# A change to a kernel

A Trainium2 kernel in raw Bass. Each change is traced through the code before it is run; then its result is given, and at the end why.

## The inputs

From the reference program:

~~~python
D_MODEL = 2048
BATCH = 1
SEQ = 256
DEPTH = 2
N_A_LAYERS = DEPTH // 2
N_B_LAYERS = DEPTH - N_A_LAYERS
RMS_EPS = 1e-6
L2_EPS = 1e-6
NEG_INF = -1e30
FORCE_SCORE = 1e4
GDN_QK_HEADS = 16
GDN_V_HEADS = 32
GDN_HEAD_DIM = 128
GDN_QK_DIM = GDN_QK_HEADS * GDN_HEAD_DIM
GDN_V_DIM = GDN_V_HEADS * GDN_HEAD_DIM
GDN_CONV_DIM = 2 * GDN_QK_DIM + GDN_V_DIM
GDN_CONV = 4
GDN_CHUNK = 64
GDN_IN_DIM = GDN_CONV_DIM + GDN_V_DIM + 2 * GDN_V_HEADS
NSA_HEADS = 16
NSA_KV_GROUPS = 4
NSA_HEADS_PER_GROUP = NSA_HEADS // NSA_KV_GROUPS
NSA_HEAD_DIM = 128
NSA_Q_DIM = NSA_HEADS * NSA_HEAD_DIM
NSA_IN_DIM = NSA_Q_DIM + 3 * NSA_HEADS
NSA_KV_DIM = 6 * NSA_KV_GROUPS * NSA_HEAD_DIM
CMP_BLOCK = 32
CMP_STRIDE = 16
CMP_HIDDEN = 256
SEL_BLOCK = 64
SEL_COUNT = 16
WINDOW = 512
Q_BLOCK = 128
SEL_RATIO = SEL_BLOCK // CMP_STRIDE
SEL_OVERLAP_W = (1.0, 2.0, 2.0, 2.0, 1.0)
FFN_HIDDEN = -(-8 * D_MODEL // (3 * 256)) * 256
kernel_name = "yoco_gdn_nsa_hybrid"
~~~

The reference program's inputs, by name, type and shape:

~~~text
x: float32 [1, 256, 2048]
mixer_norm_g: float32 [2, 2048]
ffn_norm_g: float32 [2, 2048]
ffn_w_gate_up: float32 [2, 2048, 11264]
ffn_w_down: float32 [2, 5632, 2048]
gdn_w_in: float32 [1, 2048, 12352]
gdn_conv_w: float32 [1, 4, 8192]
gdn_a_log: float32 [1, 32]
gdn_dt_bias: float32 [1, 32]
gdn_out_norm_g: float32 [1, 128]
gdn_w_out: float32 [1, 4096, 2048]
kv_norm_g: float32 [2048]
kv_w: float32 [2048, 3072]
cmp_pos: float32 [32, 128]
cmp_w1_k: float32 [4096, 256]
cmp_w2_k: float32 [256, 128]
cmp_w1_v: float32 [4096, 256]
cmp_w2_v: float32 [256, 128]
nsa_w_in: float32 [1, 2048, 2096]
nsa_w_out: float32 [1, 2048, 2048]
final_norm_g: float32 [2048]
~~~

## The kernel

This version passes the check below. Parts that the changes do not touch are left out, as marked.

~~~python
import concourse.bass as bass
from concourse import mybir
from contextlib import ExitStack
P = 128
SEQ, DM = 256, 2048
NT = SEQ // P
KT = DM // P
COLS = 512
CHK = 4
CHUNK = CHK * COLS
PIECE = CHUNK // 2
WS = 4
HEADS = 32
GROUPS = 8
FFN_H = 5632
FBLK = FFN_H // COLS
KVG = 4
CB = 15
CMPB = 32
EPS = 1e-6
RAWS = 4
LEVELS = 6
C_GDN = 16 * GROUPS
C_FFN = 12 * FBLK
C_KV, C_CMP, C_ATT = 24, 8, 32
B_FFN0 = C_GDN
B_KV = B_FFN0 + C_FFN
B_CMP = B_KV + C_KV
B_ATT = B_CMP + C_CMP
B_FFN1 = B_ATT + C_ATT
CHUNKS = B_FFN1 + C_FFN
# ... lines 32 to 34 left out
K_CD = K_D1 + 2 * P
K_CV = K_CD + NT * CB
K_SL = K_CV + NT * CB
K_EPS = K_SL + 16
K_NH = K_EPS + 1
K_END = K_NH + 8
A_CONV, A_GAIN = 0, GROUPS * 32
A_ALOG = A_GAIN + 5 * KT
A_DT = A_ALOG + HEADS
A_ONG = A_DT + HEADS
A_POS = A_ONG + P
A_END = A_POS + CMPB
GW = 36
AW = 28
PREP, SOLVE, OUT, ONCE = "prep", "solve", "out", "once"
GDN_PART = {0: "qk", 2: "v", 3: "z"}
GDN_ACC = {"qk": 0, "v": 0, "z": 1}
GDN_STEPS = [
    (7, "gates1", 0, ONCE),
    (0, "y0", 0, SOLVE), (1, "t0", 1, SOLVE), (1, "u0", 0, SOLVE),
    (2, "y1", 0, SOLVE), (3, "t1", 1, SOLVE), (3, "u1", 0, SOLVE),
    (4, "y2", 0, SOLVE), (5, "t2", 1, SOLVE), (5, "u2", 0, SOLVE),
    (6, "y3", 0, SOLVE), (7, "t3", 1, SOLVE), (7, "u3", 0, SOLVE),
    (12, "gates2", 0, ONCE),
    (8, "y4", 0, SOLVE), (9, "t4", 1, SOLVE), (9, "u4", 0, SOLVE), (9, "qk_t", 1, PREP),
    (10, "y5", 0, SOLVE), (10, "conv_qk0", None, PREP), (11, "t5", 1, SOLVE), (11, "u5", 0, SOLVE),
    (12, "nw", 1, SOLVE), (13, "ru", 0, SOLVE), (14, "v0", 1, SOLVE), (14, "conv_qk1", None, PREP),
    (15, "s", 0, SOLVE), (16, "ks", 1, SOLVE), (17, "v1", 0, SOLVE), (18, "o", 0, SOLVE), (19, "osum", None, SOLVE),
    (19, "factors", None, PREP), (20, "oscale", None, SOLVE), (20, "gb", 0, PREP), (21, "o_t", 1, SOLVE),
    (22, "silu_qk", None, PREP), (22, "squares", None, PREP), (23, "ss", 0, PREP), (25, "v_t", 1, PREP),
    (25, "k_t", 0, PREP), (26, "conv_v0", None, PREP), (27, "kkqk", 1, PREP), (27, "conv_v1", None, PREP),
    (29, "silu_v", None, PREP), (29, "lt", 1, PREP), (30, "at", 0, PREP), (31, "v_t2", 0, PREP)]
GDN_STEPS.sort(key=lambda e: e[0])
PROJ, ATT = "proj", "att"
ATT_STEPS = [
    (7, "gates", 0, ONCE),
    (0, "sc1a", 0, ATT), (0, "sc0a", 1, ATT), (2, "pt1a", 0, ATT), (2, "pt0a", 1, ATT), (4, "pva", 0, ATT),
    (5, "sc1b", 0, ATT), (5, "sc0b", 1, ATT), (7, "pt1b", 0, ATT), (7, "pt0b", 1, ATT), (9, "pvb", 0, ATT),
    (9, "scc", 1, ATT), (11, "ptc", 0, ATT), (13, "pvc", 1, ATT),
    (15, "o_t", 0, ATT), (15, "q_t", 1, PROJ)]
ATT_STEPS.sort(key=lambda e: e[0])
def steps_at(table, hs, which):
    return [(n, p, w) for h, n, p, w in table if h == hs and w in which]
# ... lines 78 to 94 left out
    def before(self, name, it):
        key = it if isinstance(it, int) and it in self.base else "body"
        pair, at = self.index[key][name]
        value = self.base[key][pair] + at
        return value if key != "body" else (it - self.lo) * self.per[pair] + value
    def after(self, name, it):
        return self.before(name, it) + 1
def gdn_uses(which):
    uses = []
    for hs in range(32):
        j = hs // 2
        if hs % 8 == 7 and j // 4 != 1 and PREP in which:
            part = GDN_PART[j // 4]
            uses.append((f"a{GDN_ACC[part]}", part))
        if hs % 2 and j // 4 == 1 and OUT in which:
            uses.append((f"a{(j + 1) % 2}", f"out{j - 4}"))
        uses += [(f"x{p}", n) for n, p, _ in steps_at(GDN_STEPS, hs, which) if p is not None]
    return uses
def ffn_uses(up, down):
    uses = [("a0", "gate"), ("a1", "up")] if up else []
    uses += [(f"a{k % 2}", f"down{k}") for k in range(4)] if down else []
    return uses + ([("x0", "hid_t")] if up else [])
def att_uses(which):
    uses = []
    for hs in range(16):
        if hs == 7 and PROJ in which:
            uses.append(("a0", "q"))
        if hs % 2 and hs >= 9 and OUT in which:
            uses.append((f"a{(hs // 2 + 1) % 2}", f"out{hs // 2 - 4}"))
        uses += [(f"x{p}", n) for n, p, _ in steps_at(ATT_STEPS, hs, which)]
    return uses
NORM_USES = [(f"x{r % 2}", f"norm{r}") for r in range(4)]
KV_USES = []
# ... lines 128 to 131 left out
CMP_USES = [("a0", "hid0"), ("a1", "hid1"), ("x0", "hid_t"), ("x1", "w2")]
ZERO = {"a0": 0, "a1": 0, "x0": 0, "x1": 0}
NORM0 = Phase(ZERO, {0: NORM_USES})
GDN = Phase(NORM0.end, {0: gdn_uses((PREP, ONCE)), 1: gdn_uses((PREP, SOLVE)), GROUPS: gdn_uses((SOLVE, OUT)),
# ... lines 136 to 139 left out
KV = Phase(NORM2.end, {0: KV_USES})
CMP = Phase(KV.end, {0: CMP_USES})
NORM3 = Phase(CMP.end, {0: NORM_USES})
ATTN = Phase(NORM3.end, {0: att_uses((PROJ, ONCE)), 1: att_uses((PROJ, ATT)), 4: att_uses((ATT, OUT)),
# ... lines 144 to 146 left out
class Chain:
    def __init__(self, eng, semaphore):
        self.eng, self.sem, self.n, self.seen = eng, semaphore, 0, 0
    def link(self, instruction):
        instruction.then_inc(self.sem, 1)
        self.n, self.seen = self.n + 1, self.seen + 1
        self.eng.wait_ge(self.sem, self.n)
    def loop(self, lo, hi, per, body):
        base = self.n
        with self.eng.Fori(lo, hi) as it:
            self.n, self.seen = (it - lo) * per + base, 0
            body(it)
            assert self.seen == per, (self.seen, per)
        self.n = base + (hi - lo) * per
def build(nc, stream, consts, params, tails, w2, gfin, x, out):
    f32, f32r = mybir.dt.float32, mybir.dt.float32r
    ALU, ACT, AX = mybir.AluOpType, mybir.ActivationFunctionType, mybir.AxisListType
    MUL, ADD, SUB = ALU.mult, ALU.add, ALU.subtract
    ds = bass.ds
    D_SC = float(P) ** -0.5
    ONE = dict(start=True, stop=True)
    ctx = ExitStack()
    def sb(name, shape, dt=f32):
        return ctx.enter_context(nc.sbuf_tensor(name, shape, dt))
    def sem(name):
        return ctx.enter_context(nc.semaphore(name))
    def psum(name):
        return ctx.enter_context(nc.psum_tensor(name, [P, NT * COLS], f32))
    with ctx:
        RAW = sb("RAW", [P, RAWS, CHUNK])
        W_HI, W_LO = (sb(n, [P, WS, PIECE], f32r) for n in ("W_HI", "W_LO"))
        X_HI, X_LO = (sb(n, [P, KT * SEQ], f32r) for n in ("X_HI", "X_LO"))
        A_HI, A_LO = (sb(n, [P, CHK * SEQ], f32r) for n in ("A_HI", "A_LO"))
        H = sb("H", [P, NT, DM])
        K, PRM = sb("K", [P, K_END]), sb("PRM", [P, A_END])
        GA, GP, CW, SM = sb("GA", [P, GROUPS * GW]), sb("GP", [P, GW]), sb("CW", [P, 32]), sb("SM", [P, 24])
        TR, UR, YR, NS0, NS1 = (sb(n, [P, 1024], f32r) for n in ("TR", "UR", "YR", "NS0", "NS1"))
        NS = [NS0, NS1]
        WORK = sb("WORK", [P, 13 * 1024 + 384])
        ACC = [psum(f"ACC{i}") for i in range(2)]
        SIDE = [psum(f"SIDE{i}") for i in range(2)]
        def w(off, n):
            return WORK[:, off:off + n]
        def tiles2(ap):
            return ap.rearrange("p (t n) -> p t n", t=NT)
        def units(ap, n=P):
            return ap.rearrange("p (u n) -> p u n", n=n)
        def each(cols, n=8, width=P):
            return cols.unsqueeze(2).broadcast_to([P, n, width])
        def every(at, n=8):
            return K[:, at:at + P].unsqueeze(1).broadcast_to([P, n, P])
        ident, tri, ones = K[:, K_ID:K_ID + P], K[:, K_TRI:K_TRI + P], K[:, K_ONE:K_ONE + P]
# ... lines 199 to 210 left out
        vS = [w(2624, 1024), w(3648, 1024)]
        b0 = 4672
        tkv, kvT = [w(b0, 1024), w(b0 + 1024, 1024)], [w(b0 + 2048, 1024), w(b0 + 3072, 1024)]
        XP, hc, hcT = w(b0 + 4096, 2048), w(b0 + 6144, 512), w(b0 + 6656, 256)
        w2s, tailraw2 = w(b0 + 7168, 512), w(b0 + 7680, KT * 48)
        qtok, qT, sm1, p1T, oacc, tmpo = [w(b0 + 1024 * i, 1024) for i in range(6)]
        sm0, p0T = w(b0 + 6144, 512), w(b0 + 6656, 512)
        pcT = WORK[0:CB, b0 + 7168:b0 + 8192]
        scc, scb, small = w(b0 + 8192, 120), w(b0 + 8320, 120), w(b0 + 8448, 64)
        gsig = w(b0 + 8512, 96)
        hn = tiles2(w(8 * 1024, NT * DM))
        gfs = w(2 * 1024, DM)
        (in_const, tail_in, w2_in, fin_in, pad_zero, hi_ready, lo_ready, w_used, x_hi, sumsq, rstd, tail_hi, tail_lo,
         gate_abs, gate_exp, gate_ea, gate_ln, gate_g, gate_cum, gate_fac, conv_done, silu_done, sq_done, rb_done,
         qkn_done, gp_ready, gbc_done, dif_done, exp_done, decay_ready, tu_ready, ns_ready, osq_done, osum_done,
         ors_done, o_scaled, zg_ready, act_hi, xp_done, xp_hi, xp_lo, mx_done, p_exp, sc_max, sc_exp, pc_ready,
         att_done, y_done, out_done, dve_chain, pool_chain) = (sem(n) for n in (
             "in_const tail_in w2_in fin_in pad_zero hi_ready lo_ready w_used x_hi sumsq rstd tail_hi tail_lo "
             "gate_abs gate_exp gate_ea gate_ln gate_g gate_cum gate_fac conv_done silu_done sq_done rb_done "
             "qkn_done gp_ready gbc_done dif_done exp_done decay_ready tu_ready ns_ready osq_done osum_done "
             "ors_done o_scaled zg_ready act_hi xp_done xp_hi xp_lo mx_done p_exp sc_max sc_exp pc_ready "
             "att_done y_done out_done dve_chain pool_chain").split())
        raw_full = [sem(f"raw_full{i}") for i in range(RAWS)]
        acc_out = [sem(f"acc_out{i}") for i in range(2)]
        side_full = [sem(f"side_full{i}") for i in range(2)]
        side_out = [sem(f"side_out{i}") for i in range(2)]
        def wait_past(eng, semaphore, n):
            if not (isinstance(n, int) and n == 0):
                eng.wait_ge(semaphore, n)
        def gdn_c(it, hs):
            if not isinstance(it, int):
                return it * 32 - 16
            return {0: 0, 1: 24, GROUPS: 32 * GROUPS - 24, GROUPS + 1: 32 * GROUPS - 16}[it] - (8 if it < 2 and hs >= 16 else 0)
        def ffn_c(base, it):
            return {0: 2 * base, FBLK: 2 * base + 24 * (FBLK - 1)}[it] if isinstance(it, int) else it * 24 + (2 * base - 8)
        def att_c(it):
            return 2 * B_ATT + {0: 0, 1: 8, 4: 40, 5: 48}[it] if isinstance(it, int) else it * 16 + (2 * B_ATT - 16)
        def gdn_which(it):
            some = {0: (PREP, ONCE), 1: (PREP, SOLVE), GROUPS: (SOLVE, OUT), GROUPS + 1: (OUT,)}
            return some[it] if isinstance(it, int) else (PREP, SOLVE, OUT)
        def gdn_section(j, which):
            return (OUT if j // 4 == 1 else PREP) in which
        def att_which(it):
            every_ = (PROJ, ATT, OUT)
            return {0: (PROJ, ONCE), 1: (PROJ, ATT), 4: (ATT, OUT), 5: (OUT,)}[it] if isinstance(it, int) else every_
        def raw_piece(h):
            return RAW[:, h // 2 % RAWS, h % 2 * PIECE:(h % 2 + 1) * PIECE]
        def products(pe, c, h, acc, hi, lo, first, last, base=0):
            pe.wait_ge(lo_ready, c + (h + 1))
            for q in range(2):
                for t in range(NT):
                    dst = ACC[acc][:, t * COLS:(t + 1) * COLS]
                    at = (base + 2 * (h % 2) + q) * SEQ + t * P
                    wh, wl = (b[:, h % WS, q * COLS:(q + 1) * COLS] for b in (W_HI, W_LO))
                    nc.tensor.matmul(dst, hi[:, at:at + P], wh, start=first and h % 2 == 0 and q == 0, stop=False)
                    nc.tensor.matmul(dst, hi[:, at:at + P], wl, start=False, stop=False)
                    m = nc.tensor.matmul(dst, lo[:, at:at + P], wh, start=False, stop=last and h % 2 == 1 and q == 1)
            m.then_inc(w_used, 1)
        def turn(pairs, p):
            for to, src in pairs:
                m = nc.tensor.transpose(SIDE[p][:, to:to + P], src, ident)
            m.then_inc(side_full[p], 1)
        def by_block(buf):
            return [((b * NT + t) * P, buf[:, t * COLS + b * P:t * COLS + (b + 1) * P])
                    for b in range(4) for t in range(NT)]
        def by_unit(buf):
            return [((hl * NT + t) * P, buf[:, (t * 4 + hl) * P:(t * 4 + hl + 1) * P])
                    for t in range(NT) for hl in range(4)]
        def norm_tensor(pe, norm, r, ready):
            wait_past(pe, side_out[r % 2], norm.before(f"norm{r}", 0))
            if ready:
                pe.wait_ge(acc_out[ready[0]], ready[1])
            turn([((q * NT + t) * P, H[:, t, (4 * r + q) * P:(4 * r + q + 1) * P]) for q in range(4)
                  for t in range(NT)], r % 2)
        def tail_tensor(pe, nth, n, width):
            wait_past(pe, side_out[0], n)
            pe.wait_ge(tail_lo, nth + 1)
            for t in range(NT):
                dst = SIDE[0][:, t * COLS:t * COLS + width]
                for kt in range(KT):
                    at = kt * SEQ + t * P
                    wh, wl = (b[:, kt * width:(kt + 1) * width] for b in (A_HI, A_LO))
                    nc.tensor.matmul(dst, X_HI[:, at:at + P], wh, start=kt == 0, stop=False)
                    nc.tensor.matmul(dst, X_HI[:, at:at + P], wl, start=False, stop=False)
                    m = nc.tensor.matmul(dst, X_LO[:, at:at + P], wh, start=False, stop=kt == KT - 1)
            m.then_inc(side_full[0], 1)
        def unit_products(p, lhs, rhs, n=8, at=0):
            for u in range(n):
                m = nc.tensor.matmul(SIDE[p][:, u * P:(u + 1) * P], lhs[:, at + u * P:at + (u + 1) * P],
                                     rhs[:, u * P:(u + 1) * P], **ONE)
            m.then_inc(side_full[p], 1)
        def gdn_step_tensor(pe, name, p, g, it):
# ... lines 303 to 363 left out
            elif name == "nw":
                pe.wait_ge(side_out[1], GDN.after("t5", it))
                unit_products(p, N, TR[:, :].bitcast(f32))
            elif name == "ru":
                pe.wait_ge(side_out[1], GDN.after("nw", it))
                unit_products(p, YR, UR)
            elif name == "v0":
                pe.wait_ge(side_out[0], GDN.after("ru", it))
                unit_products(p, UF, vb, 4)
            elif name == "s":
                pe.wait_ge(side_out[1], GDN.after("v0", it))
                unit_products(p, kd, E, 4)
            elif name == "ks":
# ... lines 377 to 392 left out
        def gdn_tensor(pe, it):
            which = gdn_which(it)
            for hs in range(32):
                j, half, c = hs // 2, hs % 2, gdn_c(it, hs)
                if j // 4 != 1 and PREP in which:
                    part, k = GDN_PART[j // 4], j % 4
                    acc = GDN_ACC[part]
                    if half == 0 and k == 0:
                        wait_past(pe, acc_out[acc], GDN.before(part, it))
                    if half == 0 and ONCE in which and j < 4:
                        pe.wait_ge(side_out[j % 2], NORM0.after(f"norm{j}", 0))
                    products(pe, c, hs, acc, X_HI, X_LO, k == 0, k == 3, 4 * k)
                if j // 4 == 1 and OUT in which:
                    acc = (j + 1) % 2
                    if half == 0:
                        pe.wait_ge(acc_out[acc], GDN.before(f"out{j - 4}", it))
                        if j == 4:
                            pe.wait_ge(side_out[1], GDN.after("o_t", it - 1))
                    products(pe, c, hs, acc, A_HI, A_LO, True, True)
                    if half and j > 4 and SOLVE not in which:
                        norm_tensor(pe, NORM1, j - 5, ((j - 5 + 1) % 2, GDN.after(f"out{j - 5}", it)))
                for name, p, w_ in steps_at(GDN_STEPS, hs, which):
                    gdn_step_tensor(pe, name, p, it - 1 if w_ == SOLVE else it, it)
            if which == (OUT,):
                norm_tensor(pe, NORM1, 3, (0, GDN.after("out3", it)))
        def ffn_tensor(pe, ph, base, norm, it, nxt):
            c = ffn_c(base, it)
            first = isinstance(it, int) and it == 0
            final_ = isinstance(it, int) and it == FBLK
            for k in range(12):
                if k < 8 and not final_:
                    if k % 4 == 0:
                        pe.wait_ge(acc_out[k // 4], ph.before("up" if k else "gate", it))
                    if first and k < 4:
                        pe.wait_ge(side_out[k % 2], norm.after(f"norm{k}", 0))
                    for half in range(2):
                        products(pe, c, 2 * k + half, k // 4, X_HI, X_LO, k % 4 == 0, k % 4 == 3, 4 * (k % 4))
                if k >= 8 and not first:
                    pe.wait_ge(acc_out[k % 2], ph.before(f"down{k - 8}", it))
                    if k == 8:
                        pe.wait_ge(side_out[0], ph.before("hid_t", it) if not final_ else ph.end["x0"])
                    for half in range(2):
                        products(pe, c, 2 * k + half, k % 2, A_HI, A_LO, True, True)
                    if final_ and nxt and k > 8:
                        norm_tensor(pe, nxt, k - 9, ((k - 9) % 2, ph.after(f"down{k - 9}", it)))
            if not final_:
                pe.wait_ge(side_out[0], ph.before("hid_t", it))
                pe.wait_ge(acc_out[1], ph.after("up", it))
                turn(by_block(hid), 0)
            elif nxt:
                norm_tensor(pe, nxt, 3, (1, ph.after("down3", it)))
# ... lines 444 to 456 left out
        def compress_tensor(pe):
            for kv in range(2):
                pe.wait_ge(xp_lo, kv + 1)
                pe.wait_ge(acc_out[kv], CMP.before(f"hid{kv}", 0))
                for k in range(8):
                    h = 8 * kv + k
                    pe.wait_ge(lo_ready, 2 * B_CMP + h + 1)
                    for q in range(4):
                        at = kv * 2048 + (4 * k + q) * 60
# ... lines 466 to 469 left out
                        m = nc.tensor.matmul(d, X_LO[:, at:at + P], wh, start=False, stop=k == 7 and q == 3)
                    m.then_inc(w_used, 1)
            for kv in range(2):
                pe.wait_ge(acc_out[kv], CMP.after(f"hid{kv}", 0))
# ... lines 474 to 479 left out
            pe.wait_ge(side_out[0], CMP.after("hid_t", 0))
            pe.wait_ge(w2_in, 16)
            for kt in range(2):
                nc.tensor.matmul(SIDE[1][:, 0:60], w2s[:, kt * P:(kt + 1) * P], hcT[:, kt * 64:kt * 64 + 60],
# ... lines 484 to 547 left out
        def att_tensor(pe, it):
# ... lines 549 to 568 left out
            if ATT not in which and OUT in which:
                norm_tensor(pe, NORM4, 3, (0, ATTN.after("out3", it)))
        def split_hi(act, c, h):
            if isinstance(c, int) and c + h >= 2 * CHUNKS:
                return
            act.wait_ge(raw_full[h // 2 % RAWS], c * 2 + 16 * (h // (2 * RAWS) + 1))
            if not (isinstance(c, int) and c + h < WS):
                act.wait_ge(w_used, c + (h + 1 - WS))
            nc.scalar.activation(W_HI[:, h % WS, :], raw_piece(h), ACT.Copy).then_inc(hi_ready, 1)
        def take_out(act, p, n, dst, src=None, func=ACT.Copy, **more):
            act.wait_ge(side_full[p], n)
            nc.scalar.activation(dst, SIDE[p][:, :] if src is None else src, func, **more).then_inc(side_out[p], 1)
        def stripe_out(acc, dst, scale, func=ACT.Copy):
            for t in range(NT):
                i = nc.scalar.activation(dst[:, t * COLS:(t + 1) * COLS], ACC[acc][:, t * COLS:(t + 1) * COLS], func,
                                         scale=scale[:, t:t + 1])
            i.then_inc(acc_out[acc], 1)
        def norm_scalar(act, norm, nth, r, gain):
            act.wait_ge(side_full[r % 2], norm.after(f"norm{r}", 0))
            for q in range(4):
                kt = 4 * r + q
                i = nc.scalar.activation(X_HI[:, kt * SEQ:(kt + 1) * SEQ], SIDE[r % 2][:, q * SEQ:(q + 1) * SEQ],
                                         ACT.Copy, scale=PRM[:, A_GAIN + gain * KT + kt:A_GAIN + gain * KT + kt + 1])
            i.then_inc(x_hi, 1)
        def squares(act, nth, ready, to):
            for p in range(2):
                if ready:
                    act.wait_ge(acc_out[p], ready[f"a{p}"])
            for t in range(NT):
                if t:
                    act.wait_ge(sumsq, 2 * nth + 1)
                nc.scalar.activation(to[t], H[:, t, :], ACT.Square, accum_out=sumsq_c[:, t:t + 1]).then_inc(sumsq, 1)
        def act_in_scalar(act, p, n, used):
            act.wait_ge(w_used, used)
            act.wait_ge(side_full[p], n)
            nc.scalar.activation(A_HI[:, :], SIDE[p][:, :], ACT.Copy).then_inc(act_hi, 1)
        def tail_scalar(act, nth, raw):
            act.wait_ge(tail_in, 16 * nth + 16)
            nc.scalar.activation(A_HI[:, 0:raw.shape[1]], raw, ACT.Copy).then_inc(tail_hi, 1)
        def gdn_step_scalar(act, name, p, g, it, used):
            n = GDN.after(name, it) if p is not None else None
            kind = name[0] if name[1:].isdigit() else name
            if name == "gates1":
                act.wait_ge(gate_abs, 1)
                nc.scalar.activation(bet, bav[:, :, 0:32], ACT.Exp, scale=-1.0).then_inc(gate_exp, 1)
                nc.scalar.activation(eal, PRM[:, A_ALOG:A_ALOG + HEADS], ACT.Exp).then_inc(gate_ea, 1)
                nc.scalar.activation(spl, spl, ACT.Exp, scale=-1.0).then_inc(gate_exp, 1)
                act.wait_ge(gate_exp, 2)
# ... lines 617 to 627 left out
            elif name == "squares":
                act.wait_ge(silu_done, g * 2 + 1)
                if not isinstance(it, int):
                    act.wait_ge(side_full[1], GDN.after("o_t", it))
                nc.scalar.activation(ES, cq, ACT.Square).then_inc(sq_done, 1)
            elif name == "silu_v":
# ... lines 634 to 659 left out
        def gdn_scalar(act, it):
            which = gdn_which(it)
            for hs in range(32):
                j, c = hs // 2, gdn_c(it, hs)
                if hs % 2 and j % 4 == 3 and j // 4 != 1 and PREP in which:
                    part = GDN_PART[j // 4]
                    act.wait_ge(w_used, c + (hs + 1))
                    if ONCE in which:
                        act.wait_ge(rstd, 1)
                    if part == "z":
                        wait_past(act, o_scaled, it)
                        stripe_out(GDN_ACC[part], zs, rstd_c, ACT.Silu)
                    else:
                        stripe_out(GDN_ACC[part], tokraw, rstd_c)
                if hs % 2 and 4 < j < 8 and which == (OUT,):
                    norm_scalar(act, NORM1, 1, j - 5, 1)
                for name, p, w_ in steps_at(GDN_STEPS, hs, which):
                    gdn_step_scalar(act, name, p, it - 1 if w_ == SOLVE else it, it, c + 16)
                if gdn_section(j, which):
                    split_hi(act, c, hs + WS)
            if which == (OUT,):
                norm_scalar(act, NORM1, 1, 3, 1)
                squares(act, 1, GDN.end, [junk, junk])
# ... lines 683 to 703 left out
        def kv_scalar(act):
            act.wait_ge(rstd, 3)
            for s in range(6):
                acc = s % 2
                for k in range(8):
                    split_hi(act, 2 * B_KV, 8 * s + k + WS)
                act.wait_ge(w_used, 2 * B_KV + 8 * s + 8)
                stripe_out(acc, vS[(s - 3) // 2] if s in (3, 5) else tkv[acc], rstd_c)
                if s not in (3, 5):
                    take_out(act, acc, KV.after(f"kv_t{s}", 0), {0: kvT[0], 1: kvT[1], 2: kT[0], 4: kT[1]}[s])
        def compress_scalar(act):
# ... lines 715 to 717 left out
            for kv in range(2):
                for k in range(8):
                    split_hi(act, 2 * B_CMP, 8 * kv + k + WS)
                act.wait_ge(w_used, 2 * B_CMP + 8 * kv + 8)
                nc.scalar.activation(hc[0:60, kv * 256:(kv + 1) * 256], ACC[kv][0:60, 0:256], ACT.Silu)\
                  .then_inc(acc_out[kv], 1)
            def rows(ap):
                return ap.rearrange("p (i n) -> p i n", n=64)[:, :, 0:60]
            take_out(act, 0, CMP.after("hid_t", 0), rows(hcT), rows(SIDE[0][:, 0:256]))
            act.wait_ge(side_full[1], CMP.after("w2", 0))
            nc.scalar.activation(kcT[:, 0:60], SIDE[1][:, 0:60], ACT.Copy)
            nc.scalar.activation(vc, SIDE[1][0:CB, COLS:2 * COLS], ACT.Copy).then_inc(side_out[1], 1)
        def att_step_scalar(act, name, p, g, it, used):
            n = ATTN.after(name, it)
# ... lines 732 to 761 left out
        def att_scalar(act, it):
            c, which = att_c(it), att_which(it)
            for hs in range(16):
# ... lines 765 to 767 left out
                if hs % 2 and (PROJ if j < 4 else OUT) in which:
                    if j == 3:
                        act.wait_ge(w_used, c + 8)
                        stripe_out(0, qtok, rstd_q)
                    if j > 4 and ATT not in which:
# ... lines 773 to 775 left out
            if ATT not in which and OUT in which:
                norm_scalar(act, NORM4, 4, 3, 4)
                squares(act, 3, ATTN.end, [junk, junk])
        def split_lo(dve, c, h):
            if isinstance(c, int) and c + h >= 2 * CHUNKS:
                return
            dve.wait_ge(hi_ready, c + (h + 1))
            nc.vector.tensor_tensor(W_LO[:, h % WS, :], raw_piece(h), W_HI[:, h % WS, :].bitcast(f32),
                                    SUB).then_inc(lo_ready, 1)
        def norm_vector(dve, norm, nth, r, gain):
            dve.wait_ge(x_hi, 4 * nth + r + 1)
            for q in range(4):
                kt = 4 * r + q
                at = slice(kt * SEQ, (kt + 1) * SEQ)
                i = nc.vector.scalar_tensor_tensor(X_LO[:, at], SIDE[r % 2][:, q * SEQ:(q + 1) * SEQ],
                                                   PRM[:, A_GAIN + gain * KT + kt:A_GAIN + gain * KT + kt + 1],
                                                   X_HI[:, at].bitcast(f32), MUL, SUB)
            i.then_inc(side_out[r % 2], 1)
        def add_to_h(dve, c, k, acc, stripe):
            dve.wait_ge(w_used, c + 2 * (k + 1))
            dst = H[:, :, stripe * COLS:(stripe + 1) * COLS]
            nc.vector.tensor_tensor(dst, dst, tiles2(ACC[acc][:, :]), ADD).then_inc(acc_out[acc], 1)
        def act_in_vector(dve, p, nth):
            dve.wait_ge(act_hi, nth)
            nc.vector.tensor_tensor(A_LO[:, :], SIDE[p][:, :], A_HI[:, :].bitcast(f32), SUB).then_inc(side_out[p], 1)
        def tail_vector(dve, nth, raw):
            dve.wait_ge(tail_hi, nth + 1)
            n = raw.shape[1]
            nc.vector.tensor_tensor(A_LO[:, 0:n], raw, A_HI[:, 0:n].bitcast(f32), SUB).then_inc(tail_lo, 1)
        ba = w(12 * 1024, 512)
        bav, bet, spl, gg = (tiles2(ba[:, a:b]) for a, b in ((0, 128), (128, 192), (192, 256), (256, 320)))
        gcl, eal, kdx, egc = ba[:, 320:416], ba[:, 416:448], ba[:, 448:480], ba[:, 480:512]
        GAg = GA[:, :].rearrange("p (g c) -> p g c", c=GW)
        def heads(ap):
            return ap.rearrange("p (g h) -> p g h", h=4)
        def conv(link, dst, nth, blocks):
            for tap in range(4):
                for b in blocks:
                    wc = CW[:, 16 * nth + 4 * b + tap:16 * nth + 4 * b + tap + 1]
                    d, src = dst[:, b * SEQ:(b + 1) * SEQ], cin[:, b, tap:tap + SEQ]
                    if tap == 0:
                        i = nc.vector.tensor_scalar(d, src, wc, None, MUL)
                    else:
                        i = nc.vector.scalar_tensor_tensor(d, src, wc, d, MUL, ADD)
                if tap < 3:
                    link(i)
            i.then_inc(conv_done, 1)
        def gates1_vector(dve, link, n):
            dve.wait_ge(side_full[0], n)
            dve.wait_ge(rstd, 1)
            for t in range(NT):
                i = nc.vector.tensor_scalar(bav[:, t, 0:64], SIDE[0][:, t * COLS:t * COLS + 64], rstd_c[:, t:t + 1],
# ... lines 828 to 855 left out
        def gdn_step_vector(dve, link, name, p, g, it):
# ... lines 857 to 863 left out
            elif name == "conv_qk0":
                link(nc.vector.tensor_copy(CW[:, :], PRM[:, ds(g * 32 + A_CONV, 32)]))
                dve.wait_ge(side_out[1], GDN.after("qk_t", it))
                conv(link, cq, 0, (0, 1))
            elif name == "conv_qk1":
# ... lines 869 to 937 left out
        def gdn_vector(dve, link, it):
            which = gdn_which(it)
            for hs in range(32):
                j, c = hs // 2, gdn_c(it, hs)
                if hs % 2 and j // 4 == 1 and OUT in which:
                    add_to_h(dve, c, j, (j + 1) % 2, j - 4)
                    if j > 4 and which == (OUT,):
                        norm_vector(dve, NORM1, 1, j - 5, 1)
                for name, p, w_ in steps_at(GDN_STEPS, hs, which):
                    gdn_step_vector(dve, link, name, p, it - 1 if w_ == SOLVE else it, it)
                if gdn_section(j, which):
                    split_lo(dve, c, hs + WS)
            if which == (OUT,):
                norm_vector(dve, NORM1, 1, 3, 1)
        def ffn_vector(dve, ph, base, it, hi0, nxt):
            c = ffn_c(base, it)
            first, final_ = (isinstance(it, int) and it == n for n in (0, FBLK))
            for k in range(12):
                if (k < 8 and final_) or (k >= 8 and first):
                    continue
                if k == 7:
                    dve.wait_ge(acc_out[0], ph.after("gate", it))
                    dve.wait_ge(w_used, c + 16)
                    for t in range(NT):
                        at = slice(t * COLS, (t + 1) * COLS)
# ... lines 963 to 975 left out
        def kv_vector(dve):
            for h in range(2 * C_KV):
                split_lo(dve, 2 * B_KV, h + WS)
        def compress_vector(dve):
            dve.wait_ge(side_out[0], KV.end["x0"])
            dve.wait_ge(side_out[1], KV.end["x1"])
            dve.wait_ge(w_used, 2 * B_CMP)
            for kv in range(2):
                if kv:
# ... lines 985 to 1000 left out
        def weigh(dve, link, p, n, b, dst):
            link(nc.vector.reciprocal(coef, sums[:, b[0] * 8:b[0] * 8 + 8]))
            link(nc.vector.tensor_tensor(coef, coef, gcol[:, b[1] * 8:b[1] * 8 + 8], MUL))
            dve.wait_ge(side_full[p], n)
            nc.vector.tensor_tensor(units(dst), units(SIDE[p][:, :]), each(coef), MUL).then_inc(side_out[p], 1)
            dve.wait_ge(side_out[p], n)
# ... lines 1007 to 1061 left out
        def att_vector(dve, link, it):
# ... lines 1063 to 1074 left out
            if ATT not in which and OUT in which:
                norm_vector(dve, NORM4, 4, 3, 4)
        def rstd_pool(pool, link, nth):
            pool.wait_ge(sumsq, 2 * nth + 2)
            link(nc.gpsimd.tensor_scalar(rstd_c, sumsq_c, 1.0 / DM, EPS, MUL, ADD))
            link(nc.gpsimd.tensor_tensor(rstd_c, rstd_c, minus_half[:, 0:2], ALU.pow))
            nc.gpsimd.tensor_scalar(SM[:, 6:8], rstd_c, -1.0, None, MUL)
            nc.gpsimd.tensor_scalar(rstd_q, rstd_c, D_SC, None, MUL).then_inc(rstd, 1)
        def gdn_step_pool(pool, link, name, p, g, it):
            kind, lv = name[0], int(name[1:]) if name[1:].isdigit() else None
            def mask(level):
                nc.gpsimd.tensor_tensor(units(NS[level % 2][:, :]), units(N), every(K_LV + level * P), MUL)\
                  .then_inc(ns_ready, 1)
            if name == "factors":
                pool.wait_ge(gp_ready, g + 1)
                nc.gpsimd.tensor_tensor(units(E), each(GP[:, 8:16]), every(K_ONE), MUL).then_inc(gbc_done, 1)
            elif name == "gb":
                pool.wait_ge(exp_done, g + 1)
                link(nc.gpsimd.tensor_tensor(units(E), units(E), every(K_LOW), MUL))
            elif name == "ss":
                pool.wait_ge(qkn_done, g + 1)
                link(nc.gpsimd.tensor_tensor(units(ES), each(GP[:, 0:8]), every(K_STR), MUL))
                nc.gpsimd.tensor_tensor(ES, ES, E, MUL).then_inc(decay_ready, 1)
            elif name == "kkqk":
                pool.wait_ge(side_out[1], GDN.after(name, it))
                link(nc.gpsimd.tensor_tensor(units(TR[:, :]), units(ES), every(K_M1), MUL))
                link(nc.gpsimd.tensor_tensor(units(TR[:, :]), units(TR[:, :].bitcast(f32)), every(K_ID), ADD))
            elif name == "lt":
                pool.wait_ge(side_out[1], GDN.after(name, it))
                mask(0)
                link(nc.gpsimd.tensor_tensor(units(UR[:, :]), units(N), every(K_M1T), MUL))
# ... lines 1106 to 1108 left out
            elif kind == "y" and lv < LEVELS - 2:
                pool.wait_ge(side_full[p], GDN.after(name, it))
                mask(lv + 2)
            elif name == "osum":
                pool.wait_ge(osum_done, g + 1)
                nc.gpsimd.tensor_tensor(ors_c, osum_c, minus_half, ALU.pow).then_inc(ors_done, 1)
        def gdn_pool(pool, link, it):
            which = gdn_which(it)
            for hs in range(32):
                for name, p, w_ in steps_at(GDN_STEPS, hs, which):
                    gdn_step_pool(pool, link, name, p, it - 1 if w_ == SOLVE else it, it)
                if hs == 31 and PREP in which:
                    pool.wait_ge(acc_out[1], GDN.after("z", it))
                    ong = PRM[:, A_ONG:A_ONG + P].unsqueeze(1).broadcast_to([P, 8, P])
                    nc.gpsimd.tensor_tensor(units(zs), units(zs), ong, MUL).then_inc(zg_ready, 1)
        block = ctx.enter_context(nc.Block())
        @block.sync
        def _(sp):
            for t in range(NT):
                sp.dma_start(H[:, t, :], x[t * P:(t + 1) * P, :]).then_inc(in_const, 16)
            sp.dma_start(K[:, :], consts).then_inc(in_const, 16)
            sp.dma_start(PRM[:, :], params).then_inc(in_const, 16)
            for k in range(RAWS):
                sp.dma_start(RAW[:, k, :], stream[k]).then_inc(raw_full[k], 16)
                if k == 1:
                    sp.dma_start(tailraw, tails[:, 0:KT * 64]).then_inc(tail_in, 16)
            def feed(first, end):
                with sp.Fori(first // RAWS, end // RAWS) as i:
                    for k in range(RAWS):
                        sp.wait_ge(lo_ready, i * 2 * RAWS + 2 * (k - RAWS + 1))
                        sp.dma_start(RAW[:, k, :], stream[i * RAWS + k]).then_inc(raw_full[k], 16)
            feed(RAWS, B_KV + 8)
            sp.wait_ge(w_used, 2 * B_KV)
            sp.wait_ge(sumsq, 6)
            sp.dma_start(w2s, w2).then_inc(w2_in, 16)
            sp.dma_start(tailraw2, tails[:, KT * 64:]).then_inc(tail_in, 16)
            feed(B_KV + 8, B_FFN1 + 8)
            sp.wait_ge(w_used, 2 * B_FFN1)
            sp.dma_start(gfs, gfin).then_inc(fin_in, 16)
            feed(B_FFN1 + 8, CHUNKS)
            for t in range(NT):
                sp.wait_ge(y_done, t + 1)
                sp.dma_start(out[t * P:(t + 1) * P, :], hn[:, t, :]).then_inc(out_done, 16)
            sp.wait_ge(out_done, 16 * NT)
        @block.tensor
        def _(pe):
            pe.wait_ge(in_const, 64)
            for r in range(4):
                norm_tensor(pe, NORM0, r, None)
            gdn_tensor(pe, 0)
            gdn_tensor(pe, 1)
            with pe.Fori(2, GROUPS) as it:
                gdn_tensor(pe, it)
            gdn_tensor(pe, GROUPS)
            gdn_tensor(pe, GROUPS + 1)
            ffn_tensor(pe, FFN0, B_FFN0, NORM1, 0, None)
            with pe.Fori(1, FBLK) as it:
                ffn_tensor(pe, FFN0, B_FFN0, NORM1, it, None)
            ffn_tensor(pe, FFN0, B_FFN0, NORM1, FBLK, NORM2)
            kv_tensor(pe)
            compress_tensor(pe)
            for r in range(4):
                norm_tensor(pe, NORM3, r, None)
            att_tensor(pe, 0)
            att_tensor(pe, 1)
            with pe.Fori(2, KVG) as it:
                att_tensor(pe, it)
            att_tensor(pe, KVG)
            att_tensor(pe, KVG + 1)
            ffn_tensor(pe, FFN1, B_FFN1, NORM4, 0, None)
            with pe.Fori(1, FBLK) as it:
                ffn_tensor(pe, FFN1, B_FFN1, NORM4, it, None)
            ffn_tensor(pe, FFN1, B_FFN1, NORM4, FBLK, None)
        @block.scalar
        def _(act):
            act.wait_ge(in_const, 64)
            for h in range(2):
                split_hi(act, 0, h)
            for r in range(4):
                norm_scalar(act, NORM0, 0, r, 0)
            for h in range(2, WS):
                split_hi(act, 0, h)
            squares(act, 0, None, [junk, junk])
            tail_scalar(act, 0, tailraw)
            gdn_scalar(act, 0)
            gdn_scalar(act, 1)
            with act.Fori(2, GROUPS) as it:
                gdn_scalar(act, it)
            gdn_scalar(act, GROUPS)
            gdn_scalar(act, GROUPS + 1)
            ffn_scalar(act, FFN0, B_FFN0, 0, 2, None)
            with act.Fori(1, FBLK) as it:
                ffn_scalar(act, FFN0, B_FFN0, it, 2, None)
            ffn_scalar(act, FFN0, B_FFN0, FBLK, 2, (NORM2, 2, 2))
            kv_scalar(act)
            compress_scalar(act)
            for r in range(4):
                norm_scalar(act, NORM3, 3, r, 3)
            tail_scalar(act, 1, tailraw2)
            att_scalar(act, 0)
            att_scalar(act, 1)
            with act.Fori(2, KVG) as it:
                att_scalar(act, it)
            att_scalar(act, KVG)
            att_scalar(act, KVG + 1)
            ffn_scalar(act, FFN1, B_FFN1, 0, 4, None)
            with act.Fori(1, FBLK) as it:
                ffn_scalar(act, FFN1, B_FFN1, it, 4, None)
            ffn_scalar(act, FFN1, B_FFN1, FBLK, 4, None)
            squares(act, 4, FFN1.end, [hn[:, 0, :], hn[:, 1, :]])
        @block.vector
        def _(dve):
            chain = Chain(dve, dve_chain)
            dve.memset(cin[:, :, 0:3], 0.0).then_inc(pad_zero, 1)
            dve.wait_ge(pad_zero, 1)
            dve.wait_ge(in_const, 64)
            for h in range(2):
                split_lo(dve, 0, h)
            for r in range(4):
                norm_vector(dve, NORM0, 0, r, 0)
            for h in range(2, WS):
                split_lo(dve, 0, h)
            tail_vector(dve, 0, tailraw)
            gdn_vector(dve, chain.link, 0)
            gdn_vector(dve, chain.link, 1)
            chain.loop(2, GROUPS, 16, lambda it: gdn_vector(dve, chain.link, it))
            gdn_vector(dve, chain.link, GROUPS)
            gdn_vector(dve, chain.link, GROUPS + 1)
            ffn_vector(dve, FFN0, B_FFN0, 0, GROUPS, None)
            with dve.Fori(1, FBLK) as it:
                ffn_vector(dve, FFN0, B_FFN0, it, GROUPS, None)
            ffn_vector(dve, FFN0, B_FFN0, FBLK, GROUPS, (NORM2, 2, 2))
            kv_vector(dve)
            compress_vector(dve)
            for r in range(4):
                norm_vector(dve, NORM3, 3, r, 3)
            tail_vector(dve, 1, tailraw2)
            att_vector(dve, chain.link, 0)
            att_vector(dve, chain.link, 1)
            chain.loop(2, KVG, 15, lambda it: att_vector(dve, chain.link, it))
            att_vector(dve, chain.link, KVG)
            att_vector(dve, chain.link, KVG + 1)
            done = GROUPS + FBLK + KVG
            ffn_vector(dve, FFN1, B_FFN1, 0, done, None)
            with dve.Fori(1, FBLK) as it:
                ffn_vector(dve, FFN1, B_FFN1, it, done, None)
            ffn_vector(dve, FFN1, B_FFN1, FBLK, done, None)
            dve.wait_ge(rstd, 5)
            dve.wait_ge(fin_in, 16)
            for t in range(NT):
                nc.vector.scalar_tensor_tensor(hn[:, t, :], H[:, t, :], rstd_c[:, t:t + 1], gfs, MUL, MUL)\
                  .then_inc(y_done, 1)
        @block.gpsimd
        def _(pool):
            chain = Chain(pool, pool_chain)
            pool.wait_ge(in_const, 64)
            rstd_pool(pool, chain.link, 0)
            gdn_pool(pool, chain.link, 0)
            gdn_pool(pool, chain.link, 1)
            chain.loop(2, GROUPS, 5, lambda it: gdn_pool(pool, chain.link, it))
            gdn_pool(pool, chain.link, GROUPS)
            for nth in range(1, 5):
                rstd_pool(pool, chain.link, nth)
def constants():
    import numpy as np
    i = np.arange(P)
    K = np.zeros((P, K_END), np.float32)
    K[:, K_ID:K_ID + P] = i[:, None] == i
# ... lines 1277 to 1280 left out
    def couples(r, c, n):
        return (r // (2 * n) == c // (2 * n)) & (r % (2 * n) >= n) & (c % (2 * n) < n)
# ... lines 1283 to 1286 left out
    FAR = 1e33
# ... lines 1288 to 1300 left out
def layout(inputs):
    import numpy as np
    f = np.ascontiguousarray
    def chunked(wm, kts, c0):
        return [wm[(k0) * P:(k0 + CHK) * P, c0:c0 + COLS].reshape(CHK, P, COLS).transpose(1, 0, 2).reshape(P, CHUNK)
                for k0 in kts]
# ... lines 1307 to 1309 left out
    def put(parts):
        nonlocal at
        for q in parts:
            stream[at] = q
            at += 1
    allk = range(0, KT, CHK)
    QK = 16 * P
# ... lines 1317 to 1325 left out
    def ffn(l):
        gu, dn = inputs["ffn_w_gate_up"][l], inputs["ffn_w_down"][l]
        for j in range(FBLK + 1):
            if j < FBLK:
                put(chunked(gu, allk, j * COLS))
                put(chunked(gu, allk, FFN_H + j * COLS))
            if j:
                for c in range(4):
                    put(chunked(dn, [4 * (j - 1)], c * COLS))
# ... lines 1335 to 1341 left out
    for it in range(KVG + 2):
# ... lines 1343 to 1372 left out
def kernel(**inputs):
    import numpy as np
    import concourse.bacc as bacc
    from concourse.bass_utils import run_bass_kernel_spmd
    arrays = layout({k: np.asarray(v) for k, v in inputs.items()})
    nc = bacc.Bacc("TRN2", target_bir_lowering=False, num_devices=1)
    args = [nc.dram_tensor(k, a.shape, mybir.dt.float32, kind="ExternalInput").ap() for k, a in arrays.items()]
    out = nc.dram_tensor("out", (SEQ, DM), mybir.dt.float32, kind="ExternalOutput").ap()
    build(nc, *args, out)
    r = run_bass_kernel_spmd(nc, [arrays], core_ids=[0])
    return r.results[0]["out"].reshape(1, SEQ, DM)
~~~

## The check

Each version is built for the chip and then run in the instruction-level simulator with its race detector on. The run must end, and the outputs must be finite and agree with the reference within bounds. A version can fail by a data race, a semaphore race, a deadlock, NaN or inf, wrong values, a read of memory that it has not written, or a refusal by the build. The simulator fills memory that was never written with NaN and refuses most reads of bytes that still belong to an earlier tile.

## Change 1, to the kernel above

~~~diff
--- before.py
+++ after.py
@@ -56,11 +56,11 @@
     (4, "y2", 0, SOLVE), (5, "t2", 1, SOLVE), (5, "u2", 0, SOLVE),
     (6, "y3", 0, SOLVE), (7, "t3", 1, SOLVE), (7, "u3", 0, SOLVE),
     (12, "gates2", 0, ONCE),
-    (8, "y4", 0, SOLVE), (9, "t4", 1, SOLVE), (9, "u4", 0, SOLVE), (9, "qk_t", 1, PREP),
-    (10, "y5", 0, SOLVE), (10, "conv_qk0", None, PREP), (11, "t5", 1, SOLVE), (11, "u5", 0, SOLVE),
-    (12, "nw", 1, SOLVE), (13, "ru", 0, SOLVE), (14, "v0", 1, SOLVE), (14, "conv_qk1", None, PREP),
+    (8, "y4", 0, SOLVE), (9, "t4", 1, SOLVE), (9, "u4", 0, SOLVE), (10, "qk_t", 1, PREP),
+    (10, "y5", 0, SOLVE), (11, "conv_qk0", None, PREP), (11, "t5", 1, SOLVE), (11, "u5", 0, SOLVE),
+    (12, "nw", 1, SOLVE), (13, "ru", 0, SOLVE), (14, "v0", 1, SOLVE), (16, "conv_qk1", None, PREP),
     (15, "s", 0, SOLVE), (16, "ks", 1, SOLVE), (17, "v1", 0, SOLVE), (18, "o", 0, SOLVE), (19, "osum", None, SOLVE),
-    (19, "factors", None, PREP), (20, "oscale", None, SOLVE), (20, "gb", 0, PREP), (21, "o_t", 1, SOLVE),
+    (19, "factors", None, PREP), (20, "oscale", None, SOLVE), (21, "gb", 0, PREP), (21, "o_t", 1, SOLVE),
     (22, "silu_qk", None, PREP), (22, "squares", None, PREP), (23, "ss", 0, PREP), (25, "v_t", 1, PREP),
     (25, "k_t", 0, PREP), (26, "conv_v0", None, PREP), (27, "kkqk", 1, PREP), (27, "conv_v1", None, PREP),
     (29, "silu_v", None, PREP), (29, "lt", 1, PREP), (30, "at", 0, PREP), (31, "v_t2", 0, PREP)]
@@ -220,12 +220,12 @@
         gsig = w(b0 + 8512, 96)
         hn = tiles2(w(8 * 1024, NT * DM))
         gfs = w(2 * 1024, DM)
-        (in_const, tail_in, w2_in, fin_in, pad_zero, hi_ready, lo_ready, w_used, x_hi, sumsq, rstd, tail_hi, tail_lo,
+        (in_head, x_in, in_const, tail_in, w2_in, fin_in, pad_zero, hi_ready, lo_ready, w_used, x_hi, sumsq, rstd, tail_hi, tail_lo,
          gate_abs, gate_exp, gate_ea, gate_ln, gate_g, gate_cum, gate_fac, conv_done, silu_done, sq_done, rb_done,
          qkn_done, gp_ready, gbc_done, dif_done, exp_done, decay_ready, tu_ready, ns_ready, osq_done, osum_done,
          ors_done, o_scaled, zg_ready, act_hi, xp_done, xp_hi, xp_lo, mx_done, p_exp, sc_max, sc_exp, pc_ready,
          att_done, y_done, out_done, dve_chain, pool_chain) = (sem(n) for n in (
-             "in_const tail_in w2_in fin_in pad_zero hi_ready lo_ready w_used x_hi sumsq rstd tail_hi tail_lo "
+             "in_head x_in in_const tail_in w2_in fin_in pad_zero hi_ready lo_ready w_used x_hi sumsq rstd tail_hi tail_lo "
              "gate_abs gate_exp gate_ea gate_ln gate_g gate_cum gate_fac conv_done silu_done sq_done rb_done "
              "qkn_done gp_ready gbc_done dif_done exp_done decay_ready tu_ready ns_ready osq_done osum_done "
              "ors_done o_scaled zg_ready act_hi xp_done xp_hi xp_lo mx_done p_exp sc_max sc_exp pc_ready "
@@ -1124,13 +1124,16 @@
         block = ctx.enter_context(nc.Block())
         @block.sync
         def _(sp):
-            for t in range(NT):
-                sp.dma_start(H[:, t, :], x[t * P:(t + 1) * P, :]).then_inc(in_const, 16)
-            sp.dma_start(K[:, :], consts).then_inc(in_const, 16)
-            sp.dma_start(PRM[:, :], params).then_inc(in_const, 16)
+            sp.dma_start(ident, consts[:, 0:P]).then_inc(in_head, 16)
+            x_tiles = x.rearrange("(t p) n -> p t n", t=NT)
             for k in range(RAWS):
+                cols = slice(k * COLS, (k + 1) * COLS)
+                sp.dma_start(H[:, :, cols], x_tiles[:, :, cols]).then_inc(x_in, 16)
+                if k == 0:
+                    sp.dma_start(PRM[:, :], params).then_inc(in_head, 16)
                 sp.dma_start(RAW[:, k, :], stream[k]).then_inc(raw_full[k], 16)
                 if k == 1:
+                    sp.dma_start(K[:, P:], consts[:, P:]).then_inc(in_const, 16)
                     sp.dma_start(tailraw, tails[:, 0:KT * 64]).then_inc(tail_in, 16)
             def feed(first, end):
                 with sp.Fori(first // RAWS, end // RAWS) as i:
@@ -1152,9 +1155,11 @@
             sp.wait_ge(out_done, 16 * NT)
         @block.tensor
         def _(pe):
-            pe.wait_ge(in_const, 64)
+            pe.wait_ge(in_head, 32)
             for r in range(4):
+                pe.wait_ge(x_in, 16 * r + 16)
                 norm_tensor(pe, NORM0, r, None)
+            pe.wait_ge(in_const, 16)
             gdn_tensor(pe, 0)
             gdn_tensor(pe, 1)
             with pe.Fori(2, GROUPS) as it:
@@ -1181,13 +1186,12 @@
             ffn_tensor(pe, FFN1, B_FFN1, NORM4, FBLK, None)
         @block.scalar
         def _(act):
-            act.wait_ge(in_const, 64)
-            for h in range(2):
-                split_hi(act, 0, h)
+            act.wait_ge(in_head, 32)
             for r in range(4):
                 norm_scalar(act, NORM0, 0, r, 0)
-            for h in range(2, WS):
-                split_hi(act, 0, h)
+                split_hi(act, 0, r)
+            act.wait_ge(x_in, 64)
+            act.wait_ge(in_const, 16)
             squares(act, 0, None, [junk, junk])
             tail_scalar(act, 0, tailraw)
             gdn_scalar(act, 0)
@@ -1221,13 +1225,11 @@
             chain = Chain(dve, dve_chain)
             dve.memset(cin[:, :, 0:3], 0.0).then_inc(pad_zero, 1)
             dve.wait_ge(pad_zero, 1)
-            dve.wait_ge(in_const, 64)
-            for h in range(2):
-                split_lo(dve, 0, h)
+            dve.wait_ge(in_head, 32)
             for r in range(4):
                 norm_vector(dve, NORM0, 0, r, 0)
-            for h in range(2, WS):
-                split_lo(dve, 0, h)
+                split_lo(dve, 0, r)
+            dve.wait_ge(in_const, 16)
             tail_vector(dve, 0, tailraw)
             gdn_vector(dve, chain.link, 0)
             gdn_vector(dve, chain.link, 1)
@@ -1261,7 +1263,7 @@
         @block.gpsimd
         def _(pool):
             chain = Chain(pool, pool_chain)
-            pool.wait_ge(in_const, 64)
+            pool.wait_ge(in_const, 16)
             rstd_pool(pool, chain.link, 0)
             gdn_pool(pool, chain.link, 0)
             gdn_pool(pool, chain.link, 1)
~~~

### Trace

1. The hunks, in order.
 a. `GDN_STEPS`: `qk_t` goes from 9 to 10, `conv_qk0` from 10 to 11, `conv_qk1` from 14 to 16, `gb` from 20 to 21. This touches the order of SIDE[0]/SIDE[1] uses, the DVE chain and `conv_done`.
 b. Two new semaphores, `in_head` and `x_in`, in both the tuple and the name string.
 c. `sync`: one ident DMA, four column DMAs of H on `x_in`, PRM on `in_head`, the rest of K on `in_const`.
 d. `tensor`: waits `in_head` 32, then `x_in` 16, 32, 48, 64, one before each norm piece, then `in_const` 16.
 e. `scalar`: waits `in_head` 32; norms and `split_hi` alternate; then `x_in` 64 and `in_const` 16.
 f. `vector`: waits `in_head` 32; norms and `split_lo` alternate; then `in_const` 16.
 g. `gpsimd`: waits `in_const` 16 in place of 64.

2. Schedule table. The sort is stable by half-step.
 SIDE[1] before: t4 (9), qk_t (9), t5 (11), nw (12). After: t4 (9), qk_t (10), t5 (11), nw. The order is unchanged.
 SIDE[0] before: o (18), gb (20), ss (23). After: o (18), gb (21), ss (23). In the list `gb` stands before `o_t`, which uses SIDE[1].
 `gdn_uses` is computed from the same table, so `GDN.before/after` values follow, and here they do not move at all.

3. Vector order. Is any pair swapped? `conv_qk0` still comes after `y5` and before `t5`. `conv_qk1` now stands in the list before `ks`, so at 16 it runs ahead of `ks`, but behind `s` (15). Only `s` and `conv_qk1` change places. The number of chain links per group stays at 16, as `chain.loop(2, GROUPS, 16, ...)` asserts. The body of `conv_qk1` is left out, and so are the offsets of cq and cin, so aliasing there cannot be settled from the print. `silu_qk`, which follows the convolutions, sits at 22, well after 16. Nothing printed is broken by the swap.

4. Could the later `qk_t` make a cycle? On PE at hs 10, j is 5, half 0: `pe.wait_ge(acc_out[acc], GDN.before(f"out{j - 4}", it))` with acc 0, which needs the qk drain at hs 7 on ACT. That drain needs only `w_used` through hs 7. At hs 9 the DVE does `add_to_h` for out0, needing `w_used` of products already issued on PE. Then at hs 10 PE issues `qk_t`, and DVE reaches `conv_qk0` at 11. Every wait points to work issued earlier. The move of `gb` only puts hs 20's remainder and hs 21's products ahead of it; its pool partner moves with it. No cycle appears.

5. Start-up: constants. `ident` is `K[:, K_ID:K_ID + P]`; the DMA brings `consts[:, 0:P]`, then `K[:, P:]` from `consts[:, P:]`. The value of K_ID is on a left-out line; being the first table, 0 is consistent with the slices, but it is not shown. Ident and PRM each add 16 to `in_head`, and every waiter asks for 32, the full total, so no partial mixture can pass it. K's remainder has `in_const` to itself and a wait for 16, again the full total.

6. Start-up: who reads PRM and K early? `norm_scalar` and `norm_vector` read PRM gains after `in_head` 32. `rstd_pool` reads `minus_half` after `in_const` 16. The pool reads A_ONG of PRM only after `acc_out[1]` from ACT, which itself waited on `in_head`. ACT and DVE pass `in_const` before the gate steps. These close.

7. Start-up: does the alternating order deadlock? ACT: norm0, split 0, norm1, split 1, norm2, split 2, norm3, split 3. DVE: the same with `split_lo`. PE's norm2 waits for `side_out[0]` of norm0 on DVE, which needs only `x_hi` 1. DVE's `split_lo` 0 needs `hi_ready` 1, hence `raw_full[0]` 16, and SP issues RAW[0] and RAW[1] with no wait at all. h=2 and 3 use slot 1. `split_hi` skips `w_used` for h < WS. All four trips run through.

8. H later. `squares` waits `x_in` 64, the total of four DMAs. DVE never waits on `x_in`, but `add_to_h` follows `w_used` from PE, which passed `x_in` 64 before any product. That path is ordered.

9. H in the norms. PE piece r reads columns 512r to 512r+511: `H[:, t, (4 * r + q) * P:...]`. Column DMA k writes `cols = slice(k * COLS, (k + 1) * COLS)`, also 512k to 512k+511, with both t. Geometry matches. Source `p t n` and destination `[P, 2, 512]` agree in shape.

10. The `x_in` counts. SP issues, with no wait between: ident, x0, PRM, RAW0, x1, RAW1, K, tailraw, x2, RAW2, x3, RAW3. All four x DMAs do `.then_inc(x_in, 16)` and can be in flight together. PE at r=0 does `pe.wait_ge(x_in, 16)`. Does 16 mean x0 has landed? The Trainium skill's page on DMA says each of up to 16 engines adds its own +1, and that when two in-flight DMAs share a semaphore, a wait for 16·(k+1) can pass before DMA k has landed, since the later one's early completions fill the count. With 128 partitions k is 16: at the wait for 32, fifteen from x1 and one from x2 can stand in for x1's 16.

11. Does another wait hold x1 back until x0 is seen? Only RAW0 stands between them on SP, issued without a wait. The same page denies completion order for DMAs of one issuing engine. So waits 32 and 48 can each be met by different increments; 64 is exact. The consequence is that PE may transpose H columns that a DMA is still writing. Other waits in this kernel avoid it: `raw_full` has one semaphore per slot, and in `feed` a slot's next DMA follows `lo_ready`; `tail_in`'s second DMA follows `sumsq` 6; `out_done` is waited on at its total.

12. Weighing. The schedule moves, the split of K and the start-up interleave close on printed lines, save for the unseen alias of `conv_qk1` and the unprinted K_ID. The fault is the shared `x_in` with intermediate waits at 32 and 48 while up to three DMAs are outstanding. It is met at the first norm piece, and the count itself is ambiguous before the bytes are. The forecast is a semaphore race; the main doubt is whether the checker orders the DMAs of one queue, in which case the version would pass.

Verdict before the run: it fails with a semaphore race (chance of passing: 22 in 100).

### Result

The version failed with a semaphore race.

~~~text
SemaphoreRace: PE (I-235) waits for semaphore $101 x_in >= 32, which can be met by SP (I-56) (incremented it to 32) and also by SP (I-62) (incremented it to 64): on hardware the wait may pass after either.
~~~

## Trying a fix

Steps 10 and 11 found it. The named wait, `x_in` >= 32, is PE's at r=1; SP's I-56 and I-62 bring the count to 32 and 64. Each column DMA gets its own semaphore, which also mends 48; ACT then waits on all four.

~~~diff
--- before.py
+++ after.py
@@ -221,14 +221,15 @@
         hn = tiles2(w(8 * 1024, NT * DM))
         gfs = w(2 * 1024, DM)
-        (in_head, x_in, in_const, tail_in, w2_in, fin_in, pad_zero, hi_ready, lo_ready, w_used, x_hi, sumsq, rstd, tail_hi, tail_lo,
+        (in_head, in_const, tail_in, w2_in, fin_in, pad_zero, hi_ready, lo_ready, w_used, x_hi, sumsq, rstd, tail_hi, tail_lo,
          gate_abs, gate_exp, gate_ea, gate_ln, gate_g, gate_cum, gate_fac, conv_done, silu_done, sq_done, rb_done,
          qkn_done, gp_ready, gbc_done, dif_done, exp_done, decay_ready, tu_ready, ns_ready, osq_done, osum_done,
          ors_done, o_scaled, zg_ready, act_hi, xp_done, xp_hi, xp_lo, mx_done, p_exp, sc_max, sc_exp, pc_ready,
          att_done, y_done, out_done, dve_chain, pool_chain) = (sem(n) for n in (
-             "in_head x_in in_const tail_in w2_in fin_in pad_zero hi_ready lo_ready w_used x_hi sumsq rstd tail_hi tail_lo "
+             "in_head in_const tail_in w2_in fin_in pad_zero hi_ready lo_ready w_used x_hi sumsq rstd tail_hi tail_lo "
              "gate_abs gate_exp gate_ea gate_ln gate_g gate_cum gate_fac conv_done silu_done sq_done rb_done "
              "qkn_done gp_ready gbc_done dif_done exp_done decay_ready tu_ready ns_ready osq_done osum_done "
              "ors_done o_scaled zg_ready act_hi xp_done xp_hi xp_lo mx_done p_exp sc_max sc_exp pc_ready "
              "att_done y_done out_done dve_chain pool_chain").split())
+        x_in = [sem(f"x_in{i}") for i in range(RAWS)]
         raw_full = [sem(f"raw_full{i}") for i in range(RAWS)]
         acc_out = [sem(f"acc_out{i}") for i in range(2)]
@@ -1129,5 +1130,5 @@
             for k in range(RAWS):
                 cols = slice(k * COLS, (k + 1) * COLS)
-                sp.dma_start(H[:, :, cols], x_tiles[:, :, cols]).then_inc(x_in, 16)
+                sp.dma_start(H[:, :, cols], x_tiles[:, :, cols]).then_inc(x_in[k], 16)
                 if k == 0:
                     sp.dma_start(PRM[:, :], params).then_inc(in_head, 16)
@@ -1158,5 +1159,5 @@
             pe.wait_ge(in_head, 32)
             for r in range(4):
-                pe.wait_ge(x_in, 16 * r + 16)
+                pe.wait_ge(x_in[r], 16)
                 norm_tensor(pe, NORM0, r, None)
             pe.wait_ge(in_const, 16)
@@ -1191,5 +1192,6 @@
                 norm_scalar(act, NORM0, 0, r, 0)
                 split_hi(act, 0, r)
-            act.wait_ge(x_in, 64)
+            for r in range(RAWS):
+                act.wait_ge(x_in[r], 16)
             act.wait_ge(in_const, 16)
             squares(act, 0, None, [junk, junk])
~~~

Each semaphore in `x_in` receives 16 from one DMA only, so every wait asks for that DMA's full count and covers exactly the columns read. PE still passes all four before its products, which orders `add_to_h`. The price is three more semaphores, and the printed names leave ample room below the 256 on the core, of which some are reserved. The remaining risk is a fault hidden by this one, likely the unseen buffers around `conv_qk1` and `s`; it weighs modestly. Chance of passing: 84 in 100.

The patched version passed the check.

The pass confirms that one semaphore per column DMA cures the fault; the patched version was not run on a chip. The split of H, the piecewise waits and the schedule moves all stay, and no order is added beyond each piece's own DMA. The wait for 48 was mended in the same patch, so no run tests it alone. ACT's four waits replace a total that was already exact.

## Why change 1 failed

The deciding rule comes from the Trainium skill's DMA page: up to 16 engines add +1 each, completion is not FIFO per issuing engine, and DMAs in flight that share a semaphore can satisfy a wait early. The original kernel shared `in_const` among four DMAs but waited only for the total, 64.

A chip could read stale data too: the page reports stale reads from this pattern in one test program on trn2. This kernel itself was not run on one.

The trace in hindsight. The forecast was right, and steps 10 and 11 decided it.

Step 11 is false in "Only RAW0 stands between them on SP": PRM is issued there as well, at k == 0. The conclusion holds for 32 and 48, since SP issues all four x DMAs with no wait between. Step 12's "It is met at the first norm piece" is not what the message reports, which is the wait of the second piece, r=1. The 48 wait fits the same rule, but the message does not name it.

The result settles step 12's doubt as far as it matters here: the checker does not order the semaphore increments of these DMAs, although one engine issued them. Step 3's "Only `s` and `conv_qk1` change places" holds for the step table alone: in `gdn_vector`, `conv_qk0` also moves behind the `add_to_h` of hs 11 and `conv_qk1` behind that of hs 15. Step 3 rested on left-out buffer offsets and step 5 on the unprinted K_ID; the patched version keeps both edits and passed.

To carry over. When one load is split into several DMAs whose consumers wait piece by piece, check that each piece has its own semaphore, or that every increment a wait does not count is ordered after that wait or after the increments it counts. Where nothing orders the DMAs that share a semaphore and the waiter knows none of them complete, only a wait for their total is exact.
